# A change to a kernel

A Trainium2 kernel in raw Bass. Each change is traced through the code before it is run; then its result is given, and at the end why.

## The inputs

From the reference program:

~~~python
D_MODEL = 1024
BATCH = 1
SEQ = 512
DEPTH = 2
EPS = 1e-6
HEAD_DIM = 64
MIX_WIDTH = D_MODEL
N_GROUPS = 4
GROUP_WIDTH = MIX_WIDTH // N_GROUPS
POOL_WINDOWS = (2, 4, 8, 16)
POOL_GROUP = GROUP_WIDTH // len(POOL_WINDOWS)
SWA_Q_HEADS = GROUP_WIDTH // HEAD_DIM
SWA_KV_HEADS = 2
SWA_GQA = SWA_Q_HEADS // SWA_KV_HEADS
SWA_WINDOW = 128
SWA_BLOCK = SWA_WINDOW
CONV_WIDTH = 3
DIFF_HEADS = GROUP_WIDTH // HEAD_DIM
DIFF_QK_DIM = HEAD_DIM // 2
DIFF_V_DIM = HEAD_DIM
Q_BLOCK = 128
SPLITS = (GROUP_WIDTH,
          SWA_Q_HEADS * HEAD_DIM, SWA_KV_HEADS * HEAD_DIM, SWA_KV_HEADS * HEAD_DIM,
          GROUP_WIDTH, GROUP_WIDTH, GROUP_WIDTH,
          DIFF_HEADS * 2 * DIFF_QK_DIM, DIFF_HEADS * 2 * DIFF_QK_DIM, DIFF_HEADS * DIFF_V_DIM)
IN_PROJ_WIDTH = sum(SPLITS)
PEER_HEADS = 8
PEER_KEYS = 128
PEER_EXPERTS = PEER_KEYS * PEER_KEYS
PEER_QUERY_DIM = 256
PEER_HALF = PEER_QUERY_DIM // 2
PEER_TOPK = 16
PEER_TOKEN_BLOCK = 128
_drawn_inputs = setup_inputs
def setup_inputs(seed: int = 0) -> dict:
    key = jax.random.key(seed)
    ks = jax.random.split(key, 24)
    nrm = lambda k, shape, scale: jax.random.normal(k, shape, jnp.float32) * scale
    gain = lambda k, shape: 1.0 + 0.02 * jax.random.normal(k, shape, jnp.float32)
    L = DEPTH
    return {
        "x": nrm(ks[0], (BATCH, SEQ, D_MODEL), 1.0),
        "norm1_g": gain(ks[1], (L, D_MODEL)),
        "w_in": nrm(ks[2], (L, D_MODEL, IN_PROJ_WIDTH), D_MODEL ** -0.5),
        "w_pool": nrm(ks[3], (L, len(POOL_WINDOWS), POOL_GROUP, POOL_GROUP), POOL_GROUP ** -0.5),
        "swa_q_norm": gain(ks[4], (L, HEAD_DIM)),
        "swa_k_norm": gain(ks[5], (L, HEAD_DIM)),
        "swa_sinks": nrm(ks[6], (L, SWA_Q_HEADS), 1.0),
        "conv_w": nrm(ks[7], (L, CONV_WIDTH, GROUP_WIDTH), CONV_WIDTH ** -0.5),
        "diff_q_norm": gain(ks[8], (L, DIFF_QK_DIM)),
        "diff_k_norm": gain(ks[9], (L, DIFF_QK_DIM)),
        "lam_q1": nrm(ks[10], (L, DIFF_QK_DIM), 0.1),
        "lam_k1": nrm(ks[11], (L, DIFF_QK_DIM), 0.1),
        "lam_q2": nrm(ks[12], (L, DIFF_QK_DIM), 0.1),
        "lam_k2": nrm(ks[13], (L, DIFF_QK_DIM), 0.1),
        "out_norm_g": gain(ks[14], (L, MIX_WIDTH)),
        "w_out": nrm(ks[15], (L, MIX_WIDTH, D_MODEL), MIX_WIDTH ** -0.5),
        "norm2_g": gain(ks[16], (L, D_MODEL)),
        "w_query": nrm(ks[17], (L, D_MODEL, PEER_HEADS * PEER_QUERY_DIM), D_MODEL ** -0.5),
        "sub_keys": nrm(ks[18], (L, 2, PEER_KEYS, PEER_HALF), PEER_HALF ** -0.5),
        "peer_u": nrm(ks[19], (L, PEER_EXPERTS, D_MODEL), D_MODEL ** -0.5),
        "peer_v": nrm(ks[20], (L, PEER_EXPERTS, D_MODEL), PEER_HEADS ** -0.5),
    }
def setup_inputs(seed=0):
    import zlib
    import numpy as np
    out = dict(_drawn_inputs(seed))
    spreads = {}
    factors = {'swa_q_norm': 2.946,
     'swa_k_norm': 2.768,
     'swa_sinks': 8.0,
     'diff_q_norm': 2.854,
     'diff_k_norm': 2.723}
    for name, (base, spread) in spreads.items():
        noise = np.random.default_rng([zlib.crc32(name.encode()), seed]).standard_normal(out[name].shape)
        drawn = base * np.exp(spread * noise) if base else spread * noise
        out[name] = __import__('jax').numpy.asarray(drawn.astype(out[name].dtype))
    for name, factor in factors.items():
        out[name] = (out[name] * factor).astype(out[name].dtype)
    return out
~~~

## The kernel

This version passes the check below. Parts that the changes do not touch are left out, as marked.

~~~python
import math
from contextlib import ExitStack
from itertools import chain as chain_of
import numpy as np
import concourse.bass as bass
from concourse import mybir
DEPTH, SEQ, DM = 2, 512, 1024
P = 128
HALF = 256
TT = HALF // P
NBLK = 2 * DEPTH
KD = DM // P
EPS = 1e-6
PAD = 16
HEADS, TOPK, NKEYS = 8, 16, 128
CH = 4
CHUNKS = HEADS * TT * TOPK // CH
SLOTS = 10
NDIAG = 4
WS = 4
BIG = 3.0e38
MASK = -1.0e30
ZQB, ZKB, ZQD, ZKD = (0, 1), 2, (3, 4), (5, 6)
NORMED = 7
ZP, ZH, ZG, ZC = (7, 8), (9, 12), (10, 13), (11, 14)
NZ = 15
NV = 3
AHEAD = (4, 2)
MEANS_AT, CONV_AT = (2, 4), (6, 8)
POOL_AT = 9
WBLOCKS = NZ + NV + 8 + 16
ITEMS = 16
YORDER = (4, 5, 0, 1, 2, 3, 6, 7)
SP_G1, SP_G2, SP_OG, SP_QKG, SP_CONV, SP_SINK, SP_LAM = 0, 8, 16, 24, 31, 37, 41
SP_N = SP_LAM + 128
CC_ID, CC_O64, CC_O32, CC_DB, CC_DD, CC_IOTA, CC_INVW, CC_CORR, CC_SLI, CC_EPS, CC_ID64 = (
    0, 128, 256, 384, 640, 1152, 1168, 1170, 1202, 1206, 1207)
QUAD = 64
CC_N = CC_ID64 + QUAD
def slope(h):
    return 2.0 ** -(h + 1)
def lam_init(layer):
    return 0.8 - 0.6 * float(np.exp(-0.3 * layer))
def layout_jobs(half):
    jobs = [(("xT", t, h), "dve", None) for t in range(TT) for h in range(2)]
    for i in range(NORMED + NV):
        jobs.append((("z", i), "act", i) if i < NORMED else (("v", i - NORMED), "act", i))
        if 0 < i <= NORMED:
            jobs.append((("n", i - 1), "act", None))
    scores = lambda a: [(("s", a, k), "dve", None) for k in range(1 if a < 8 else 2)]
    ahead = AHEAD[half]
    for a in range(ahead):
        jobs += scores(a)
    for a in range(ITEMS + 1):
# ... lines 55 to 61 left out
            jobs.append((("z", NORMED + a), "act", NV + NORMED + a))
        if a == POOL_AT:
            jobs += [(("pool", j), "act", None) for j in range(2)]
        if a > POOL_AT:
            jobs.append((("y", a - POOL_AT - 1), "act", None))
    jobs += [(("y", i), "act", None) for i in range(ITEMS - POOL_AT, 8)]
    jobs += [(("out", i), "dve", NZ + NV + i) for i in range(8)]
    jobs += [(("x2T", t, h), "dve", None) for t in range(TT) for h in range(2)]
    for i in range(16):
# ... lines 71 to 75 left out
JOBS = [layout_jobs(half) for half in range(2)]
NJOBS = len(JOBS[0])
JOB_AT = [{name: n for n, (name, _, _) in enumerate(jobs)} for jobs in JOBS]
JOB_BY = {name: by for name, by, _ in JOBS[0]}
JOBS_OF = {by: sum(b == by for _, b, _ in JOBS[0]) for by in ("act", "dve")}
JOB_NTH = [{name: sum(b == by for _, b, _ in jobs[:n + 1]) for n, (name, by, _) in enumerate(jobs)} for jobs in JOBS]
W_JOB = {w: name for name, _, w in JOBS[0] if w is not None}
BANKS = 6
def work(half):
    return ([9, 6, 6] + [8] * (NORMED + NV) + [6] + [11] * 8 + [12 if half else 10] * (ITEMS - 7)
            + [10] * (8 - ITEMS + POOL_AT) + [8] * 8 + [9, 6, 6] + [8, 8, 2] * HEADS + [3] * 4)
SLICES = len(work(0))
TAIL = 3 * (HEADS - 1) + 4
def item(a, t0):
    swa = a < 8
    t, h = t0 + a % 8 // 4, a % 4
    return swa, t, h, (max(t - 1, 0) if swa else 0)
def build(nc, x_d, wall_d, small_d, consts_d, g2b_d, late_d, uv_d, out_d):
    f32, u32 = mybir.dt.float32, mybir.dt.uint32
    ALU, ACT, AX = mybir.AluOpType, mybir.ActivationFunctionType, mybir.AxisListType.X
    ctx = ExitStack()
    with ctx:
        def sb(name, *shape, dt=f32):
            return ctx.enter_context(nc.sbuf_tensor(name, [P, *shape], dt))
        def sem(name):
            return ctx.enter_context(nc.semaphore(name))
        x = sb("x", SEQ // P, DM)
        gather = sb("gather", SLOTS, 2 * DM)
        xnT = sb("xnT", KD, HALF)
        shared = sb("shared", 16 * HALF + 512)
# ... lines 106 to 113 left out
        yT = sb("yT", 8, HALF)
# ... lines 115 to 119 left out
        cc = sb("cc", CC_N)
        g2b = sb("g2b", DM)
        late = sb("late", 4, P)
        wpool, skt = late[:, 0:2, :], late[:, 2:4, :]
        sq = sb("sq", 2, HALF)
        sd = sb("sd", 2, HALF)
        pt_all = sb("pt", 1024)
        pt = [pt_all[:, :].rearrange("p (s k) -> p s k", s=n) for n in AHEAD]
# ... lines 128 to 160 left out
        bank = [ctx.enter_context(nc.psum_tensor(f"bank{i}", [P, 512], f32)) for i in range(BANKS)]
        ysum = ctx.enter_context(nc.psum_tensor("ysum", [P, DM], f32))
# ... lines 163 to 168 left out
        s_ready = sem("s_ready")
        s_done = {"act": sem("s_done_act"), "dve": sem("s_done_dve")}
# ... lines 171 to 173 left out
        s_sd = sem("s_sd")
        s_xn = sem("s_xn")
        s_sq = sem("s_sq")
        s_nrm = sem("s_nrm")
        s_pd = sem("s_pd")
        s_cv = sem("s_cv")
        s_nb = sem("s_nb")
# ... lines 181 to 195 left out
        s_out = sem("s_out")
        def ready(eng, m, name):
            eng.wait_ge(s_ready, m * NJOBS + JOB_AT[m % 2][name] + 1)
        def done(eng, m, name):
            by = JOB_BY[name]
            eng.wait_ge(s_done[by], m * JOBS_OF[by] + JOB_NTH[m % 2][name])
        def bank_of(m, name):
            return bank[(m * NJOBS + JOB_AT[m % 2][name]) % BANKS]
        ident = cc[:, CC_ID:CC_ID + P]
        ones64 = cc[:, CC_O64:CC_O64 + P]
        ones32 = cc[:, CC_O32:CC_O32 + P]
        eps = cc[:, CC_EPS:CC_EPS + 1]
        ident64 = cc[:, CC_ID64:CC_ID64 + QUAD]
        CONSTS = 16 * 2
        def zcol(layer, first):
            return small[:, layer, first:first + 1]
        def z_home(i, half):
            c = half * HALF
            if i == ZKB:
                return kB[:, c:c + HALF]
            if i in ZKD:
                return kD[:, i - ZKD[0], c:c + HALF]
            if i in ZP:
                return pT[:, i - ZP[0], PAD + c:PAD + c + HALF]
            order = ZQB + ZQD + ZH + ZG + ZC
            return zt[:, order.index(i), :]
        def head_start(mixer, ran=0):
            for _ in range(SLICES - TAIL - ran):
                next(mixer)
            return mixer
        def interleave(m, mixer, peer, first, slices_first=False):
# ... lines 227 to 253 left out
            def load_w(n):
                m, b = divmod(n, WBLOCKS)
                if n >= WS:
                    pm, pb = divmod(n - WS, WBLOCKS)
                    ready(sp, pm, W_JOB[pb])
                sp.dma_start(w[:, n % WS, :, :], wall_d[m // 2, b]).then_inc(s_w[n % WS], 16)
# ... lines 260 to 292 left out
        def mixer_pe(pe, m):
            layer, half = divmod(m, 2)
            t0 = half * TT
            def start(name):
                n = m * NJOBS + JOB_AT[half][name]
                if n >= BANKS:
                    pm, pj = divmod(n - BANKS, NJOBS)
                    done(pe, pm, JOBS[pm % 2][pj][0])
                return bank_of(m, name)
            def weights(b):
                n = m * WBLOCKS + b
                pe.wait_ge(s_w[n % WS], 16 * (n // WS + 1))
                return w[:, n % WS, :, :]
            def transposes(kind, which):
                yield
                for t in range(TT):
                    pe.wait_ge(s_xn, 4 * m + which + t + 1)
                    for h in range(2):
                        ps = start((kind, t, h))
                        for k in range(4):
                            d = 4 * h + k
                            mm = nc.tensor.transpose(ps[:, k * P:(k + 1) * P], xn[:, t, d * P:(d + 1) * P], ident)
                        mm.then_inc(s_ready, 1)
                    yield
            def project(name, b):
                wt = weights(b)
                ps = start(name)
                for d in range(KD):
                    mm = nc.tensor.matmul(ps[:, 0:HALF], wt[:, d, :], xnT[:, d, :], start=d == 0, stop=d == KD - 1)
                mm.then_inc(s_ready, 1)
            if m == 0:
                pe.wait_ge(s_const, CONSTS)
            yield from transposes("xT", 0)
            done(pe, m, ("xT", TT - 1, 1))
            for i in range(NORMED + NV):
                if i < NORMED:
                    project(("z", i), i)
                else:
                    wt = weights(i)
                    ps = start(("v", i - NORMED))
                    for t in range(TT):
                        for d in range(KD):
                            mm = nc.tensor.matmul(ps[:, t * P:(t + 1) * P], xnT[:, d, t * P:(t + 1) * P], wt[:, d, :],
                                                  start=d == 0, stop=d == KD - 1)
                    mm.then_inc(s_ready, 1)
                if 0 < i <= NORMED:
                    ps = start(("n", i - 1))
                    pe.wait_ge(s_sq, 15 * m + i)
                    nc.tensor.matmul(ps[:, 0:HALF], ones64 if i - 1 <= ZKB else ones32, sq[:, (15 * m + i - 1) % 2, :],
                                     start=True, stop=True).then_inc(s_ready, 1)
                yield
            ahead = AHEAD[half]
            at, ptb = sc[half], pt[half]
            def sum_squares(n):
                ps = start(("y", n))
                pe.wait_ge(s_sq, 15 * m + NORMED + n + 1)
                nc.tensor.matmul(ps[:, 0:HALF], ones64, sq[:, (15 * m + NORMED + n) % 2, :], start=True, stop=True)\
                    .then_inc(s_ready, 1)
            def attn_scores(a):
                swa, t, h, k0 = item(a, t0)
                tq, keys = (t - t0) * P, slice(k0 * P, (t + 1) * P)
                for mp in range(1 if swa else 2):
                    ps = start(("s", a, mp))
                    if swa:
                        rows = slice(64 * (h // 2), 64 * (h // 2) + 64)
                        q, k = zt[rows, h % 2, tq:tq + P], kB[rows, keys]
                    else:
                        row = 64 * (h % 2) + 32 * mp
                        rows = slice(row, row + 32)
                        q, k = zt[rows, 2 + h // 2, tq:tq + P], kD[rows, h // 2, keys]
                    nc.tensor.matmul(ps[:, 0:(t + 1 - k0) * P], q, k, start=True, stop=True).then_inc(s_ready, 1)
            pe.wait_ge(s_nrm, 15 * m + NORMED)
            for a in range(ahead):
                attn_scores(a)
            yield
            for a in range(ITEMS + 1):
                if a < ITEMS:
                    swa, t, h, k0 = item(a, t0)
                    ps = start(("t", a))
                    pe.wait_ge(s_pw, ITEMS * m + a + 1)
                    for b in range(t + 1 - k0):
                        mm = nc.tensor.transpose(ps[:, b * P:(b + 1) * P], at[:, a % ahead, 0, b * P:(b + 1) * P], ident)
                    mm.then_inc(s_ready, 1)
                    if a + ahead < ITEMS:
                        attn_scores(a + ahead)
                if a:
# ... lines 379 to 384 left out
                    for b in range(n):
                        mm = nc.tensor.matmul(ps[rows, 0:P], vAll[:, k0 + b, col:col + 64],
                                              ptb[:, (a - 1) % ahead, b * P:(b + 1) * P], start=b == 0, stop=b == n - 1)
                    mm.then_inc(s_ready, 1)
                if a < NZ - NORMED:
                    project(("z", NORMED + a), NV + NORMED + a)
                if a == POOL_AT:
                    pe.wait_ge(s_late, 16 * (layer + 1))
                    for j in range(2):
                        ps = start(("pool", j))
                        pe.wait_ge(s_pd, 2 * m + j + 1)
                        nc.tensor.matmul(ps[:, 0:HALF], wpool[:, j, :], pd[:, j, :], start=True, stop=True)\
                            .then_inc(s_ready, 1)
                if a > POOL_AT:
                    sum_squares(a - POOL_AT - 1)
                yield
            for n in range(ITEMS - POOL_AT, 8):
                sum_squares(n)
                yield
            pe.wait_ge(s_nrm, 15 * m + 13)
            for i in range(8):
                wt = weights(NZ + NV + i)
                ps = start(("out", i))
                for t in range(TT):
                    for n, c in enumerate(YORDER):
                        if i == t == 0 and n == 6:
                            pe.wait_ge(s_nrm, 15 * m + 15)
                        mm = nc.tensor.matmul(ps[:, t * P:(t + 1) * P], yT[:, c, t * P:(t + 1) * P], wt[:, c, :],
                                              start=n == 0, stop=n == 7)
                mm.then_inc(s_ready, 1)
                yield
            yield from transposes("x2T", 2)
            done(pe, m, ("x2T", TT - 1, 1))
            def key_scores(t, h):
                ps = start(("sk", t, h))
                done(pe, m, ("q", 2 * h + 1))
                for k in range(2):
                    hc = 2 * h + k
                    mm = nc.tensor.matmul(ps[:, k * P:(k + 1) * P], qT[:, hc, t * P:(t + 1) * P],
                                          skt[:, k, :], start=True, stop=True)
                mm.then_inc(s_ready, 1)
# ... lines 426 to 449 left out
        def peer_pe(pe, m):
            for c in range(CHUNKS):
                chunk_pe(pe, m * CHUNKS + c)
                yield
        @block.tensor
        def _(pe):
            first = head_start(mixer_pe(pe, 0))
            for m in range(NBLK):
                interleave(m, lambda n: mixer_pe(pe, n), peer_pe(pe, m), first, slices_first=True)
        def mixer_act(act, m):
# ... lines 460 to 462 left out
            def x_rms(which):
                for t in range(TT):
                    if m == 0 and which == 0:
                        act.wait_ge(s_xin[t], 16)
                    nc.scalar.activation(xn[:, t, :], x[:, t0 + t, :], ACT.Square, accum_out=ss[:, which + t:which + t + 1])\
                        .then_inc(s_actc, 1)
                    actc[0] += 1
                    act.wait_ge(s_actc, actc[0])
                    nc.scalar.activation(sdv[:, which + t:which + t + 1], ss[:, which + t:which + t + 1], ACT.Sqrt,
                                         bias=eps, scale=mean).then_inc(s_sd, 1)
                for _ in range(TT + 1):
                    yield
            def square(n, src):
                nn = 15 * m + n
                if nn >= 2:
                    pm, pn = divmod(nn - 2, 15)
                    ready(act, pm, ("n", pn) if pn < NORMED else ("y", pn - NORMED))
                nc.scalar.activation(sq[:, nn % 2, :], src, ACT.Square).then_inc(s_sq, 1)
            def root(name, n, width):
                nn = 15 * m + n
                ready(act, m, name)
                if nn >= 2:
                    act.wait_ge(s_nrm, nn - 1)
                nc.scalar.activation(sd[:, nn % 2, :], bank_of(m, name)[:, 0:HALF], ACT.Sqrt, bias=eps,
                                     scale=1.0 / width).then_inc(s_done["act"], 1)
            def empty(name, out, in_):
                ready(act, m, name)
                nc.scalar.activation(out, in_, ACT.Copy).then_inc(s_done["act"], 1)
            if m == 0:
                act.wait_ge(s_const, CONSTS)
# ... lines 493 to 499 left out
            for i in range(NORMED + NV):
                if i < NORMED:
                    empty(("z", i), z_home(i, half), bank_of(m, ("z", i))[:, 0:HALF])
                    done(act, m, ("z", i))
                    square(i, z_home(i, half))
                else:
                    empty(("v", i - NORMED), vAll[:, t0:t0 + TT, (i - NORMED) * P:(i - NORMED + 1) * P],
                          bank_of(m, ("v", i - NORMED))[:, 0:HALF].rearrange("p (t c) -> p t c", t=TT))
                if 0 < i <= NORMED:
                    root(("n", i - 1), i - 1, 64 if i - 1 <= ZKB else 32)
                yield
            ahead = AHEAD[half]
            at, ptb = sc[half], pt[half]
# ... lines 513 to 515 left out
            def square_y(n):
                if n in complete:
                    complete[n]()
                square(NORMED + n, yT[:, YORDER[n], :])
            def attn_exp(a):
                swa, t, h, k0 = item(a, t0)
                s, cols = a % ahead, (t + 1 - k0) * P
                act.wait_ge(s_nb, ITEMS * m + a + 1)
                scale = (64 ** -0.5) * slope(h) if swa else (32 ** -0.5) * slope(4 + h)
                for mp in range(1 if swa else 2):
                    e = nc.scalar.activation(at[:, s, mp, 0:cols], at[:, s, mp, 0:cols], ACT.Exp,
                                             bias=st[:, s, 2 + mp:3 + mp], scale=scale,
                                             accum_out=st[:, s, 4 + mp:5 + mp])
                if swa:
                    e = nc.scalar.activation(st[:, s, 6:7], small[:, layer, SP_SINK + h:SP_SINK + h + 1], ACT.Exp,
                                             bias=st[:, s, 2:3])
                e.then_inc(s_ex, 1)
# ... lines 533 to 537 left out
            for a in range(ITEMS + 1):
                if a < ITEMS:
# ... lines 540 to 544 left out
                    nc.scalar.activation(ptb[:, a % ahead, 0:cols], bank_of(m, ("t", a))[:, 0:cols], ACT.Copy)\
                        .then_inc(s_done["act"], 1)
                if a:
                    swa, t, h, k0 = item(a - 1, t0)
# ... lines 549 to 554 left out
                if a == POOL_AT:
                    for j in range(2):
                        empty(("pool", j), yT[:, j, :], bank_of(m, ("pool", j))[:, 0:HALF])
                if a > POOL_AT:
                    root(("y", a - POOL_AT - 1), NORMED + a - POOL_AT - 1, 64)
                if a >= POOL_AT:
                    square_y(a - POOL_AT)
                if half and a + ahead < ITEMS:
                    attn_exp(a + ahead)
                yield
            for n in range(ITEMS - POOL_AT, 8):
                if n + 1 < 8:
                    square_y(n + 1)
                root(("y", n), NORMED + n, 64)
                yield
            for i in range(8):
                yield
            done(act, m, ("out", 7))
            yield from x_rms(2)
            def key_scores(t, h):
                if m:
                    act.wait_ge(s_idx, TT * HEADS * (m - 1) + HEADS * t + h + 1)
                empty(("sk", t, h), scores[:, t, 2 * h:2 * h + 2, :],
                      bank_of(m, ("sk", t, h))[:, 0:2 * NKEYS].rearrange("p (c k) -> p c k", c=2))
# ... lines 579 to 588 left out
        def gate_exp(act, g):
            act.wait_ge(s_gm, g + 1)
            nc.scalar.activation(gate_e[:, :], best_v[:, :], ACT.Exp, bias=neg_best[:, :],
                                 accum_out=gate_s[:, 0:1]).then_inc(s_ge, 1)
        def last_diagonals(act, c):
            for j in range(CH):
                n, k = c * CH + j, c % 4 * CH + j
                act.wait_ge(s_hlast, j + 1)
                nc.scalar.activation(gel[:, c % 2, j:j + 1], hdot[:, c % 2, j:j + 1], ACT.Gelu).then_inc(s_gl, 1)
                act.wait_ge(s_gl, c + j + 1)
                nc.scalar.activation(amp[:, c % 2, j:j + 1], gel[:, c % 2, j:j + 1], ACT.Copy,
                                     scale=gate[:, c // 4 % 2, k:k + 1]).then_inc(s_a, 1)
                act.wait_ge(s_a, n + 1)
                act.wait_ge(s_yc, n - NDIAG + 1)
                nc.scalar.activation(diag[:, n % NDIAG, :], ident64, ACT.Copy, scale=amp[:, c % 2, j:j + 1]).then_inc(s_dg, 1)
# ... lines 604 to 619 left out
        def peer_act(act, m):
            for c in range(CHUNKS):
                if m * CHUNKS + c == NBLK * CHUNKS - 1:
                    last_diagonals(act, m * CHUNKS + c)
                else:
                    diagonals(act, m * CHUNKS + c)
                g = m * TT * HEADS + c // 4 + 1
                if c % 4 == 1 and g < NBLK * TT * HEADS:
                    gate_exp(act, g)
                yield
# ... lines 630 to 632 left out
        def _(act):
            mixer = mixer_act(act, 0)
            next(mixer)
            act.wait_ge(s_lsum, 1)
            nc.scalar.activation(lam_e[:, :, :], lam_s[:, :, :], ACT.Exp).then_inc(s_lexp, 1)
            first = head_start(mixer, 1)
            gate_exp(act, 0)
            for m in range(NBLK):
                interleave(m, lambda n: mixer_act(act, n), peer_act(act, m), first)
        V = nc.vector
        chained = [0]
        def chain(dve, ins):
            chained[0] += 1
            ins.then_inc(s_chain, 1)
            dve.wait_ge(s_chain, chained[0])
        def mixer_dve(dve, m):
            layer, half = divmod(m, 2)
            t0 = half * TT
            def normalise_x(which, kind, gain, rr):
                for t in range(TT):
                    dve.wait_ge(s_sd, 4 * m + which + t + 1)
                    chain(dve, V.reciprocal(rr[t], sdv[:, which + t:which + t + 1]))
                    V.tensor_scalar(xn[:, t, :], x[:, t0 + t, :], rr[t], None, ALU.mult).then_inc(s_xn, 1)
                yield
                for t in range(TT):
                    for h in range(2):
                        ready(dve, m, (kind, t, h))
                        V.tensor_tensor(
                            xnT[:, 4 * h:4 * h + 4, t * P:(t + 1) * P],
                            bank_of(m, (kind, t, h))[:, :].rearrange("p (k c) -> p k c", k=4),
                            small[:, layer, gain + 4 * h:gain + 4 * h + 4].unsqueeze(2).to_broadcast([P, 4, P]),
                            ALU.mult).then_inc(s_done["dve"], 1)
                    yield
            def normalise(n, tile, gain):
                nn = 15 * m + n
                done(dve, m, ("n", n) if n < NORMED else ("y", n - NORMED))
                chain(dve, V.reciprocal(sd[:, nn % 2, :], sd[:, nn % 2, :]))
                V.scalar_tensor_tensor(tile, tile, gain, sd[:, nn % 2, :], ALU.mult, ALU.mult).then_inc(s_nrm, 1)
            if m == 0:
                for t in range(TT):
                    dve.wait_ge(s_xin[t], 16)
# ... lines 674 to 676 left out
                dve.wait_ge(s_x, 2 * m - 2)
            yield from normalise_x(0, "xT", SP_G1, [r1[:, t:t + 1] for t in range(TT)])
            for i in range(NORMED + NV):
                if 0 < i <= NORMED:
                    normalise(i - 1, z_home(i - 1, half), zcol(layer, SP_QKG + i - 1))
                yield
            ahead = AHEAD[half]
            at = sc[half]
            def attn_bias(a):
                swa, t, h, k0 = item(a, t0)
                s, cols = a % ahead, (t + 1 - k0) * P
                scale = (64 ** -0.5) * slope(h) if swa else (32 ** -0.5) * slope(4 + h)
                for mp in range(1 if swa else 2):
                    ready(dve, m, ("s", a, mp))
                    bias = cc[:, CC_DB + 256 - cols:CC_DB + 256] if swa else cc[:, CC_DD + 512 - cols:CC_DD + 512]
                    V.tensor_tensor_reduce(out=at[:, s, mp, 0:cols], in0=bank_of(m, ("s", a, mp))[:, 0:cols], in1=bias,
                                           scale=1.0, scalar=-BIG, op0=ALU.add, op1=ALU.max,
                                           accum_out=st[:, s, mp:mp + 1]).then_inc(s_done["dve"], 1)
                done(dve, m, ("s", a, 0 if swa else 1))
                if swa:
                    chain(dve, V.tensor_scalar(st[:, s, 0:1], st[:, s, 0:1], scale, None, ALU.mult))
                    chain(dve, V.tensor_tensor(st[:, s, 0:1], st[:, s, 0:1],
                                               small[:, layer, SP_SINK + h:SP_SINK + h + 1], ALU.max))
                    V.tensor_scalar(st[:, s, 2:3], st[:, s, 0:1], -1.0, None, ALU.mult).then_inc(s_nb, 1)
                else:
                    V.tensor_scalar(st[:, s, 2:4], st[:, s, 0:2], -scale, None, ALU.mult).then_inc(s_nb, 1)
            def attn_weights(a):
                swa, t, h, k0 = item(a, t0)
                s, cols = a % ahead, (t + 1 - k0) * P
                dve.wait_ge(s_ex, ITEMS * m + a + 1)
                if swa:
                    chain(dve, V.tensor_tensor(st[:, s, 7:8], st[:, s, 4:5], st[:, s, 6:7], ALU.add))
                    chain(dve, V.reciprocal(st[:, s, 8:9], st[:, s, 7:8]))
                    V.tensor_scalar(at[:, s, 0, 0:cols], at[:, s, 0, 0:cols], st[:, s, 8:9], None, ALU.mult)\
                        .then_inc(s_pw, 1)
                else:
                    chain(dve, V.reciprocal(st[:, s, 8:10], st[:, s, 4:6]))
                    chain(dve, V.tensor_tensor(st[:, s, 10:11], st[:, s, 9:10], neg_lam[:, layer:layer + 1], ALU.mult))
                    chain(dve, V.tensor_scalar(at[:, s, 0, 0:cols], at[:, s, 0, 0:cols], st[:, s, 8:9], None, ALU.mult))
                    V.scalar_tensor_tensor(at[:, s, 0, 0:cols], at[:, s, 1, 0:cols], st[:, s, 10:11],
                                           at[:, s, 0, 0:cols], ALU.mult, ALU.add).then_inc(s_pw, 1)
# ... lines 718 to 747 left out
            def conv_tile(j):
                done(dve, m, ("z", ZC[j]))
                hh, gg, cg = (z_home(z[j], half) for z in (ZH, ZG, ZC))
                yc = yT[:, 4 + j, :]
                chain(dve, V.tensor_tensor(cT[:, j, PAD + c0:PAD + c0 + HALF], cg, hh, ALU.mult))
                tap = [cT[:, j, PAD + c0 - 2 + k:PAD + c0 - 2 + k + HALF] for k in range(3)]
                wc = [zcol(layer, SP_CONV + 2 * k + j) for k in range(3)]
                chain(dve, V.tensor_scalar(yc, tap[0], wc[0], None, ALU.mult))
                chain(dve, V.scalar_tensor_tensor(yc, tap[1], wc[1], yc, ALU.mult, ALU.add))
                chain(dve, V.scalar_tensor_tensor(yc, tap[2], wc[2], yc, ALU.mult, ALU.add))
                V.tensor_tensor(yc, yc, gg, ALU.mult).then_inc(s_cv, 1)
            def normalise_y(n):
                normalise(NORMED + n, yT[:, YORDER[n], :], zcol(layer, SP_OG + YORDER[n]))
            for a in range(ahead):
                attn_bias(a)
            attn_weights(0)
            yield
            for a in range(ITEMS + 1):
# ... lines 766 to 773 left out
                    conv_tile(CONV_AT.index(a))
                if half and a + 1 < ITEMS:
                    attn_weights(a + 1)
                if a > POOL_AT:
                    normalise_y(a - POOL_AT - 1)
                yield
            for n in range(ITEMS - POOL_AT, 8):
                normalise_y(n)
                yield
            for i in range(8):
                ready(dve, m, ("out", i))
                V.tensor_tensor(x[:, t0:t0 + TT, i * P:(i + 1) * P],
                                bank_of(m, ("out", i))[:, 0:HALF].rearrange("p (t c) -> p t c", t=TT),
                                x[:, t0:t0 + TT, i * P:(i + 1) * P], ALU.add).then_inc(s_done["dve"], 1)
                yield
            done(dve, m, ("out", 7))
# ... lines 790 to 792 left out
        def top16(dve, vals, spare, tv, ti):
            chain(dve, V.max(tv[:, 0:8], vals))
            V.max_index(ti[:, 0:8], tv[:, 0:8], vals)
            chain(dve, V.match_replace(spare, tv[:, 0:8], vals, -BIG))
            chain(dve, V.max(tv[:, 8:16], spare))
            chain(dve, V.max_index(ti[:, 8:16], tv[:, 8:16], spare))
        def route_keys(dve, m, head):
            t, h = divmod(head, HEADS)
            done(dve, m, ("sk", t, h))
            for c in range(2):
                top16(dve, scores[:, t, 2 * h + c, :], sc2[:, c, :], top_v[:, c, :], top_i[:, c, :])
            V.tensor_copy(top_f[:, :, :], top_i[:, :, :])
            chain(dve, V.tensor_tensor(cand[:, :, :], top_v[:, 0, :].unsqueeze(2).to_broadcast([P, TOPK, TOPK]),
                                       top_v[:, 1, :].unsqueeze(1).to_broadcast([P, TOPK, TOPK]), ALU.add))
# ... lines 807 to 825 left out
        def route_gate(dve, m, head):
            g = m * TT * HEADS + head
            dve.wait_ge(s_ge, g + 1)
            if g >= 2:
                dve.wait_ge(s_a, (g - 1) * TOPK)
            chain(dve, V.reciprocal(gate_s[:, 1:2], gate_s[:, 0:1]))
            V.tensor_scalar(gate[:, g % 2, :], gate_e[:, :], gate_s[:, 1:2], None, ALU.mult).then_inc(s_gate, 1)
        def peer_dve(dve, m):
            layer = m // 2
            def add_tile(tg):
                dve.wait_ge(s_yc, (tg + 1) * HEADS * TOPK)
                t = tg % (SEQ // P)
                for q in range(2):
                    for hf in range(2):
                        toks, outs = (slice(QUAD * i, QUAD * (i + 1)) for i in (q, hf))
                        part = x[toks, t, hf * 512:(hf + 1) * 512]
                        e = V.tensor_tensor(part, ysum[outs, q * 512:(q + 1) * 512], part, ALU.add)
                        if q == hf == 1:
                            e.then_inc(s_x, 1)
# ... lines 845 to 910 left out
def columns():
    a, qb, kb, vb, h, b, c, qd, kd, vd = np.cumsum([0, 256, 256, 128, 128, 256, 256, 256, 256, 256])
    r = np.arange
    heads = lambda first, hs: np.concatenate([first + 64 * h + r(64) for h in hs])
    tiles = [heads(qb, (0, 2)), heads(qb, (1, 3)), kb + r(128), qd + r(128), qd + 128 + r(128),
             kd + r(128), kd + 128 + r(128), vb + r(128), vd + r(128), vd + 128 + r(128),
             a + r(128), a + 128 + r(128)]
    for j in range(2):
        tiles += [first + 128 * j + r(128) for first in (h, b, c)]
    return np.concatenate(tiles)
def layout_weights(w_in, w_out, w_query):
    both = np.concatenate([w_in[:, :, columns()], w_out, w_query], axis=2)
    tiled = both.reshape(DEPTH, KD, P, WBLOCKS, P)
    return np.ascontiguousarray(tiled.transpose(0, 3, 2, 1, 4))
def layout_small(i):
    out = np.zeros((P, DEPTH, SP_N), np.float32)
    for l in range(DEPTH):
# ... lines 928 to 931 left out
        for n, name in enumerate(["swa_q_norm"] * 2 + ["swa_k_norm"] + ["diff_q_norm"] * 2 + ["diff_k_norm"] * 2):
            g = i[name][l]
            s[:, SP_QKG + n] = np.tile(g, P // g.size)
# ... lines 935 to 940 left out
def layout_consts():
    c = np.zeros((P, CC_N), np.float32)
    q = np.arange(P)[:, None]
    c[:, CC_ID:CC_ID + P] = np.eye(P)
    c[:, CC_O64:CC_O64 + P] = q // 64 == np.arange(P)[None] // 64
    c[:, CC_O32:CC_O32 + P] = q // 32 == np.arange(P)[None] // 32
    dist = q + 128 - np.arange(256)[None]
    c[:, CC_DB:CC_DB + 256] = np.where((dist >= 0) & (dist < 128), -dist * math.sqrt(64), MASK)
    dist = q + 384 - np.arange(512)[None]
# ... lines 950 to 957 left out
    for rows, base in ((slice(0, 64), 0), (slice(64, 128), 1)):
# ... lines 959 to 964 left out
def kernel(**inputs):
# ... lines 966 to 984 left out
    aps = [nc.dram_tensor(n, a.shape, mybir.dt.from_np(a.dtype), kind="ExternalInput").ap() for n, a in arrays.items()]
    out = nc.dram_tensor("y_out", (SEQ, DM), mybir.dt.float32, kind="ExternalOutput").ap()
# ... lines 987 to 990 left out
~~~

## The check

Each version is built for the chip and then run in the instruction-level simulator with its race detector on. The run must end, and the outputs must be finite and agree with the reference within bounds. A version can fail by a data race, a semaphore race, a deadlock, NaN or inf, wrong values, a read of memory that it has not written, or a refusal by the build. The simulator fills memory that was never written with NaN and refuses most reads of bytes that still belong to an earlier tile.

## Change 1, to the kernel above

~~~diff
--- before.py
+++ after.py
@@ -28,15 +28,25 @@
 AHEAD = (4, 2)
 MEANS_AT, CONV_AT = (2, 4), (6, 8)
 POOL_AT = 9
+YSQ_AT = {9: (0, 1), 10: (2, 3), 11: (4, 5), 15: (6,), 16: (7,)}
+YSUM_AT = 12
+YA = 6
 WBLOCKS = NZ + NV + 8 + 16
 ITEMS = 16
 YORDER = (4, 5, 0, 1, 2, 3, 6, 7)
 SP_G1, SP_G2, SP_OG, SP_QKG, SP_CONV, SP_SINK, SP_LAM = 0, 8, 16, 24, 31, 37, 41
 SP_N = SP_LAM + 128
-CC_ID, CC_O64, CC_O32, CC_DB, CC_DD, CC_IOTA, CC_INVW, CC_CORR, CC_SLI, CC_EPS, CC_ID64 = (
-    0, 128, 256, 384, 640, 1152, 1168, 1170, 1202, 1206, 1207)
+CC_ID, CC_DB, CC_DD, CC_IOTA, CC_INVW, CC_CORR, CC_SLI, CC_EPS, CC_ID64 = (
+    0, 128, 384, 896, 912, 914, 946, 950, 951)
 QUAD = 64
-CC_N = CC_ID64 + QUAD
+GROUPS = 32
+CC_S64 = CC_ID64 + QUAD
+CC_S32 = CC_S64 + P + 30
+CC_SPREAD = CC_S32 + P + 28
+CC_N = CC_SPREAD + 4 * P
+def norm_rows(n):
+    n64 = n if n <= ZKB else n - NORMED
+    return (2 * n64, 2) if n <= ZKB or n >= NORMED else (6 + 4 * (n - ZKB - 1), 4)
 def slope(h):
     return 2.0 ** -(h + 1)
 def lam_init(layer):
@@ -45,8 +55,9 @@
     jobs = [(("xT", t, h), "dve", None) for t in range(TT) for h in range(2)]
     for i in range(NORMED + NV):
         jobs.append((("z", i), "act", i) if i < NORMED else (("v", i - NORMED), "act", i))
-        if 0 < i <= NORMED:
-            jobs.append((("n", i - 1), "act", None))
+        if i == NORMED:
+            jobs.append((("zs", 0), "act", None))
+    jobs += [(("zb", j), "dve", None) for j in range(4)]
     scores = lambda a: [(("s", a, k), "dve", None) for k in range(1 if a < 8 else 2)]
     ahead = AHEAD[half]
     for a in range(ahead):
@@ -62,9 +73,11 @@
             jobs.append((("z", NORMED + a), "act", NV + NORMED + a))
         if a == POOL_AT:
             jobs += [(("pool", j), "act", None) for j in range(2)]
-        if a > POOL_AT:
-            jobs.append((("y", a - POOL_AT - 1), "act", None))
-    jobs += [(("y", i), "act", None) for i in range(ITEMS - POOL_AT, 8)]
+        if a == YSUM_AT:
+            jobs.append((("ys", 0), "act", None))
+        if a == YSUM_AT + 2:
+            jobs += [(("yb", j), "dve", None) for j in range(3)]
+    jobs += [(("ys", 1), "act", None), (("yb", 3), "dve", None)]
     jobs += [(("out", i), "dve", NZ + NV + i) for i in range(8)]
     jobs += [(("x2T", t, h), "dve", None) for t in range(TT) for h in range(2)]
     for i in range(16):
@@ -82,8 +95,8 @@
 W_JOB = {w: name for name, _, w in JOBS[0] if w is not None}
 BANKS = 6
 def work(half):
-    return ([9, 6, 6] + [8] * (NORMED + NV) + [6] + [11] * 8 + [12 if half else 10] * (ITEMS - 7)
-            + [10] * (8 - ITEMS + POOL_AT) + [8] * 8 + [9, 6, 6] + [8, 8, 2] * HEADS + [3] * 4)
+    return ([9, 6, 6] + [6] * NORMED + [8, 6, 12] + [6] + [11] * 8 + [12 if half else 10] * (ITEMS - 7)
+            + [6] * 2 + [8] * 8 + [9, 6, 6] + [8, 8, 2] * HEADS + [3] * 4)
 SLICES = len(work(0))
 TAIL = 3 * (HEADS - 1) + 4
 def item(a, t0):
@@ -121,7 +134,8 @@
         g2b = sb("g2b", DM)
         late = sb("late", 4, P)
         wpool, skt = late[:, 0:2, :], late[:, 2:4, :]
-        sq = sb("sq", 2, HALF)
+        sq_z = shared[:, 10 * HALF:(10 + NORMED) * HALF].rearrange("p (i t) -> p i t", t=HALF)
+        sq_y = xnT
         sd = sb("sd", 2, HALF)
         pt_all = sb("pt", 1024)
         pt = [pt_all[:, :].rearrange("p (s k) -> p s k", s=n) for n in AHEAD]
@@ -174,7 +188,7 @@
         s_sd = sem("s_sd")
         s_xn = sem("s_xn")
         s_sq = sem("s_sq")
-        s_nrm = sem("s_nrm")
+        s_root = sem("s_root")
         s_pd = sem("s_pd")
         s_cv = sem("s_cv")
         s_nb = sem("s_nb")
@@ -202,8 +216,6 @@
         def bank_of(m, name):
             return bank[(m * NJOBS + JOB_AT[m % 2][name]) % BANKS]
         ident = cc[:, CC_ID:CC_ID + P]
-        ones64 = cc[:, CC_O64:CC_O64 + P]
-        ones32 = cc[:, CC_O32:CC_O32 + P]
         eps = cc[:, CC_EPS:CC_EPS + 1]
         ident64 = cc[:, CC_ID64:CC_ID64 + QUAD]
         CONSTS = 16 * 2
@@ -320,6 +332,25 @@
                 for d in range(KD):
                     mm = nc.tensor.matmul(ps[:, 0:HALF], wt[:, d, :], xnT[:, d, :], start=d == 0, stop=d == KD - 1)
                 mm.then_inc(s_ready, 1)
+            def sum_squares(name, tiles):
+                ps = start(name)
+                for n in tiles:
+                    pe.wait_ge(s_sq, 15 * m + n + 1)
+                    row, groups = norm_rows(n)
+                    first = CC_S64 + 30 - row if groups == 2 else CC_S32 + 28 - row
+                    mm = nc.tensor.matmul(ps[:, 0:HALF], cc[:, first:first + P],
+                                          sq_z[:, n, :] if n < NORMED else sq_y[:, n - NORMED, :],
+                                          start=n == tiles[0], stop=n == tiles[-1])
+                mm.then_inc(s_ready, 1)
+            def spread(name, group, tiles):
+                ps = start(name)
+                pe.wait_ge(s_root, group)
+                for n in tiles:
+                    rows = slice(GROUPS * (n % 4), GROUPS * (n % 4) + GROUPS)
+                    mm = nc.tensor.matmul(ps[:, (n - tiles[0]) * HALF:(n - tiles[0] + 1) * HALF],
+                                          cc[rows, CC_SPREAD + n // 4 * P:CC_SPREAD + (n // 4 + 1) * P],
+                                          sd[rows, (group - 1) % 2, :], start=True, stop=True)
+                mm.then_inc(s_ready, 1)
             if m == 0:
                 pe.wait_ge(s_const, CONSTS)
             yield from transposes("xT", 0)
@@ -335,19 +366,14 @@
                             mm = nc.tensor.matmul(ps[:, t * P:(t + 1) * P], xnT[:, d, t * P:(t + 1) * P], wt[:, d, :],
                                                   start=d == 0, stop=d == KD - 1)
                     mm.then_inc(s_ready, 1)
-                if 0 < i <= NORMED:
-                    ps = start(("n", i - 1))
-                    pe.wait_ge(s_sq, 15 * m + i)
-                    nc.tensor.matmul(ps[:, 0:HALF], ones64 if i - 1 <= ZKB else ones32, sq[:, (15 * m + i - 1) % 2, :],
-                                     start=True, stop=True).then_inc(s_ready, 1)
+                if i == NORMED:
+                    sum_squares(("zs", 0), range(NORMED))
+                if i == NORMED + NV - 1:
+                    for j in range(4):
+                        spread(("zb", j), 3 * m + 1, range(2 * j, min(2 * j + 2, NORMED)))
                 yield
             ahead = AHEAD[half]
             at, ptb = sc[half], pt[half]
-            def sum_squares(n):
-                ps = start(("y", n))
-                pe.wait_ge(s_sq, 15 * m + NORMED + n + 1)
-                nc.tensor.matmul(ps[:, 0:HALF], ones64, sq[:, (15 * m + NORMED + n) % 2, :], start=True, stop=True)\
-                    .then_inc(s_ready, 1)
             def attn_scores(a):
                 swa, t, h, k0 = item(a, t0)
                 tq, keys = (t - t0) * P, slice(k0 * P, (t + 1) * P)
@@ -361,7 +387,7 @@
                         rows = slice(row, row + 32)
                         q, k = zt[rows, 2 + h // 2, tq:tq + P], kD[rows, h // 2, keys]
                     nc.tensor.matmul(ps[:, 0:(t + 1 - k0) * P], q, k, start=True, stop=True).then_inc(s_ready, 1)
-            pe.wait_ge(s_nrm, 15 * m + NORMED)
+            done(pe, m, ("zb", 3))
             for a in range(ahead):
                 attn_scores(a)
             yield
@@ -395,20 +421,24 @@
                         pe.wait_ge(s_pd, 2 * m + j + 1)
                         nc.tensor.matmul(ps[:, 0:HALF], wpool[:, j, :], pd[:, j, :], start=True, stop=True)\
                             .then_inc(s_ready, 1)
-                if a > POOL_AT:
-                    sum_squares(a - POOL_AT - 1)
-                yield
-            for n in range(ITEMS - POOL_AT, 8):
-                sum_squares(n)
-                yield
-            pe.wait_ge(s_nrm, 15 * m + 13)
+                if a == YSUM_AT:
+                    sum_squares(("ys", 0), range(NORMED, NORMED + YA))
+                if a == YSUM_AT + 2:
+                    for j in range(3):
+                        spread(("yb", j), 3 * m + 2, range(NORMED + 2 * j, NORMED + 2 * j + 2))
+                yield
+            sum_squares(("ys", 1), range(NORMED + YA, NORMED + 8))
+            yield
+            spread(("yb", 3), 3 * m + 3, range(NORMED + YA, NORMED + 8))
+            yield
+            done(pe, m, ("yb", 2))
             for i in range(8):
                 wt = weights(NZ + NV + i)
                 ps = start(("out", i))
                 for t in range(TT):
                     for n, c in enumerate(YORDER):
                         if i == t == 0 and n == 6:
-                            pe.wait_ge(s_nrm, 15 * m + 15)
+                            done(pe, m, ("yb", 3))
                         mm = nc.tensor.matmul(ps[:, t * P:(t + 1) * P], yT[:, c, t * P:(t + 1) * P], wt[:, c, :],
                                               start=n == 0, stop=n == 7)
                 mm.then_inc(s_ready, 1)
@@ -472,19 +502,15 @@
                                          bias=eps, scale=mean).then_inc(s_sd, 1)
                 for _ in range(TT + 1):
                     yield
-            def square(n, src):
-                nn = 15 * m + n
-                if nn >= 2:
-                    pm, pn = divmod(nn - 2, 15)
-                    ready(act, pm, ("n", pn) if pn < NORMED else ("y", pn - NORMED))
-                nc.scalar.activation(sq[:, nn % 2, :], src, ACT.Square).then_inc(s_sq, 1)
-            def root(name, n, width):
-                nn = 15 * m + n
+            def square(n, dst, src):
+                nc.scalar.activation(dst, src, ACT.Square).then_inc(s_sq, 1)
+            def root(name, group):
                 ready(act, m, name)
-                if nn >= 2:
-                    act.wait_ge(s_nrm, nn - 1)
-                nc.scalar.activation(sd[:, nn % 2, :], bank_of(m, name)[:, 0:HALF], ACT.Sqrt, bias=eps,
-                                     scale=1.0 / width).then_inc(s_done["act"], 1)
+                if group >= 2:
+                    pm, pg = divmod(group - 2, 3)
+                    ready(act, pm, (("zb", 3), ("yb", 2), ("yb", 3))[pg])
+                nc.scalar.activation(sd[:, group % 2, :], bank_of(m, name)[:, 0:HALF], ACT.Sqrt, bias=eps)\
+                    .then_inc(s_done["act"], 1)
             def empty(name, out, in_):
                 ready(act, m, name)
                 nc.scalar.activation(out, in_, ACT.Copy).then_inc(s_done["act"], 1)
@@ -501,12 +527,12 @@
                 if i < NORMED:
                     empty(("z", i), z_home(i, half), bank_of(m, ("z", i))[:, 0:HALF])
                     done(act, m, ("z", i))
-                    square(i, z_home(i, half))
+                    square(i, sq_z[:, i, :], z_home(i, half))
                 else:
                     empty(("v", i - NORMED), vAll[:, t0:t0 + TT, (i - NORMED) * P:(i - NORMED + 1) * P],
                           bank_of(m, ("v", i - NORMED))[:, 0:HALF].rearrange("p (t c) -> p t c", t=TT))
-                if 0 < i <= NORMED:
-                    root(("n", i - 1), i - 1, 64 if i - 1 <= ZKB else 32)
+                if i == NORMED:
+                    root(("zs", 0), 3 * m)
                 yield
             ahead = AHEAD[half]
             at, ptb = sc[half], pt[half]
@@ -516,7 +542,7 @@
             def square_y(n):
                 if n in complete:
                     complete[n]()
-                square(NORMED + n, yT[:, YORDER[n], :])
+                square(NORMED + n, sq_y[:, n, :], yT[:, YORDER[n], :])
             def attn_exp(a):
                 swa, t, h, k0 = item(a, t0)
                 s, cols = a % ahead, (t + 1 - k0) * P
@@ -555,18 +581,16 @@
                 if a == POOL_AT:
                     for j in range(2):
                         empty(("pool", j), yT[:, j, :], bank_of(m, ("pool", j))[:, 0:HALF])
-                if a > POOL_AT:
-                    root(("y", a - POOL_AT - 1), NORMED + a - POOL_AT - 1, 64)
-                if a >= POOL_AT:
-                    square_y(a - POOL_AT)
+                for n in YSQ_AT.get(a, ()):
+                    square_y(n)
+                if a == YSUM_AT:
+                    root(("ys", 0), 3 * m + 1)
                 if half and a + ahead < ITEMS:
                     attn_exp(a + ahead)
                 yield
-            for n in range(ITEMS - POOL_AT, 8):
-                if n + 1 < 8:
-                    square_y(n + 1)
-                root(("y", n), NORMED + n, 64)
-                yield
+            root(("ys", 1), 3 * m + 2)
+            yield
+            yield
             for i in range(8):
                 yield
             done(act, m, ("out", 7))
@@ -663,11 +687,21 @@
                             small[:, layer, gain + 4 * h:gain + 4 * h + 4].unsqueeze(2).to_broadcast([P, 4, P]),
                             ALU.mult).then_inc(s_done["dve"], 1)
                     yield
-            def normalise(n, tile, gain):
-                nn = 15 * m + n
-                done(dve, m, ("n", n) if n < NORMED else ("y", n - NORMED))
-                chain(dve, V.reciprocal(sd[:, nn % 2, :], sd[:, nn % 2, :]))
-                V.scalar_tensor_tensor(tile, tile, gain, sd[:, nn % 2, :], ALU.mult, ALU.mult).then_inc(s_nrm, 1)
+            def reciprocal_root(name, group):
+                done(dve, m, name)
+                V.reciprocal(sd[:, group % 2, :], sd[:, group % 2, :]).then_inc(s_root, 1)
+            def normalise(name, tiles):
+                ready(dve, m, name)
+                for n, (tile, gain) in enumerate(tiles):
+                    e = V.scalar_tensor_tensor(tile, tile, gain, bank_of(m, name)[:, n * HALF:(n + 1) * HALF],
+                                               ALU.mult, ALU.mult)
+                e.then_inc(s_done["dve"], 1)
+            def normalise_z(j):
+                normalise(("zb", j), [(z_home(i, half), zcol(layer, SP_QKG + i))
+                                      for i in range(2 * j, min(2 * j + 2, NORMED))])
+            def normalise_y(j):
+                normalise(("yb", j), [(yT[:, YORDER[n], :], zcol(layer, SP_OG + YORDER[n]))
+                                      for n in (2 * j, 2 * j + 1)])
             if m == 0:
                 for t in range(TT):
                     dve.wait_ge(s_xin[t], 16)
@@ -677,8 +711,11 @@
                 dve.wait_ge(s_x, 2 * m - 2)
             yield from normalise_x(0, "xT", SP_G1, [r1[:, t:t + 1] for t in range(TT)])
             for i in range(NORMED + NV):
-                if 0 < i <= NORMED:
-                    normalise(i - 1, z_home(i - 1, half), zcol(layer, SP_QKG + i - 1))
+                if i == NORMED + 1:
+                    reciprocal_root(("zs", 0), 3 * m)
+                if i == NORMED + NV - 1:
+                    for j in range(4):
+                        normalise_z(j)
                 yield
             ahead = AHEAD[half]
             at = sc[half]
@@ -756,8 +793,6 @@
                 chain(dve, V.scalar_tensor_tensor(yc, tap[1], wc[1], yc, ALU.mult, ALU.add))
                 chain(dve, V.scalar_tensor_tensor(yc, tap[2], wc[2], yc, ALU.mult, ALU.add))
                 V.tensor_tensor(yc, yc, gg, ALU.mult).then_inc(s_cv, 1)
-            def normalise_y(n):
-                normalise(NORMED + n, yT[:, YORDER[n], :], zcol(layer, SP_OG + YORDER[n]))
             for a in range(ahead):
                 attn_bias(a)
             attn_weights(0)
@@ -774,12 +809,16 @@
                     conv_tile(CONV_AT.index(a))
                 if half and a + 1 < ITEMS:
                     attn_weights(a + 1)
-                if a > POOL_AT:
-                    normalise_y(a - POOL_AT - 1)
-                yield
-            for n in range(ITEMS - POOL_AT, 8):
-                normalise_y(n)
-                yield
+                if a == YSUM_AT + 1:
+                    reciprocal_root(("ys", 0), 3 * m + 1)
+                if a == YSUM_AT + 2:
+                    for j in range(3):
+                        normalise_y(j)
+                yield
+            reciprocal_root(("ys", 1), 3 * m + 2)
+            yield
+            normalise_y(3)
+            yield
             for i in range(8):
                 ready(dve, m, ("out", i))
                 V.tensor_tensor(x[:, t0:t0 + TT, i * P:(i + 1) * P],
@@ -942,8 +981,13 @@
     c = np.zeros((P, CC_N), np.float32)
     q = np.arange(P)[:, None]
     c[:, CC_ID:CC_ID + P] = np.eye(P)
-    c[:, CC_O64:CC_O64 + P] = q // 64 == np.arange(P)[None] // 64
-    c[:, CC_O32:CC_O32 + P] = q // 32 == np.arange(P)[None] // 32
+    c[:, CC_S64:CC_S32] = np.where((np.arange(P + 30)[None] - 30) % GROUPS == q // 64, 1 / 64, 0)
+    c[:, CC_S32:CC_SPREAD] = np.where((np.arange(P + 28)[None] - 28) % GROUPS == q // 32, 1 / 32, 0)
+    for n in range(NORMED + 8):
+        row, groups = norm_rows(n)
+        for g in range(groups):
+            cols = slice(CC_SPREAD + n // 4 * P + g * P // groups, CC_SPREAD + n // 4 * P + (g + 1) * P // groups)
+            c[GROUPS * (n % 4) + row + g, cols] = 1.0
     dist = q + 128 - np.arange(256)[None]
     c[:, CC_DB:CC_DB + 256] = np.where((dist >= 0) & (dist < 128), -dist * math.sqrt(64), MASK)
     dist = q + 384 - np.arange(512)[None]
~~~

### Trace

1. The hunks, in order.
- Constants: `YSQ_AT`, `YSUM_AT`, `YA`; the `CC_*` offsets are repacked; `CC_S64`, `CC_S32`, `CC_SPREAD` and `norm_rows` are added.
- Jobs: `n` and `y` become `zs`, `zb` 0-3, `ys` 0-1 and `yb` 0-3. `work` changes.
- Buffers: `sq` goes. `sq_z` lies in `shared`, and `sq_y` is `xnT`.
- Semaphores: `s_nrm` goes and `s_root` comes.
- PE: `sum_squares` accumulates 7, 6 or 2 tiles in one bank. `spread` does one or two matmuls with K=32 in one bank.
- ACT: squares go to the new homes, with three roots per block into `sd`.
- DVE: three reciprocals of `sd`, then products that read PSUM.
- Constants data: selectors and spread rows.

2. Constant offsets. IOTA 896+16=912, INVW 914, CORR 946, SLI 950, EPS 951, ID64 ends at 1015=`CC_S64`. S32 is 1173, SPREAD 1329 and `CC_N` 1841. Nothing overlaps. Growth is 570 words (2280 B) less 2048 B for `sq`, a net 232 B; the total cannot be formed.

3. Selectors. Does row `row+g` receive group g? For S64 the slice starts at 30-row, so column c is nonzero where (c-row)%32 == q//64. That holds at c=row+g in all four 32-row copies. n=2 gives rows 4,5; n=3 gives 6..9; n=6 gives 18..21; n=14 gives 14,15. First offsets run 16..30 for S64 and 10..22 for S32, inside both widths. The weights 1/64 and 1/32 replace the removed `scale`. All 128 rows are written, and unused ones hold sqrt(eps), whose reciprocal is about 1000. It is finite and meets a zero weight. The numbers close.

4. Spread data. n=0 uses chunk 0 rows 0-31, n=7 uses chunk 1 rows 96-127, and n=14 uses chunk 3 rows 64-95. Both operands take the same `rows`, starting at 0/32/64/96, as the legal tile starts require.

5. Ring order. Block jobs: xT 0-3, z 4-10, v0 11, zs 12, v1 13, v2 14, zb 15-18. PE issues v0 then zs at i=7, and v2 then zb at i=9. `start(("zb", 3))` waits for job 12, emptied by ACT at i=7. At the end the order is yb0-2, t15, o14, o15, ys1, yb3: ys1 waits for yb0 and yb3 for yb1, both DVE work of a=14. A middle case is ys0 at a=12, half 1, which waits for the second map of s13, an earlier DVE slice. (`o` here stands for the output job whose name is left out.) ACT and DVE take their jobs in the list's order, so the nth counts agree.

6. `s_root` and `sd`. Groups 3m, 3m+1, 3m+2 bring the count to 3m+1, 3m+2, 3m+3, the very values `spread` waits for. It reads `(group - 1) % 2`, the slot just written. For group 3, `divmod(1,3)` gives (0,1), so ACT waits for yb2 of block 0, the last reader of slot 1. Group 2 waits for zb3. Closed by `ready(act, pm, ...)`.

7. `s_sq`. Squares go 0..6, then n=0..7 at a=9,9,10,10,11,11,15,16: 15 per block, in order. ys0 needs 15m+13, reached at a=11; ys1 needs 15m+15, reached at a=16. The `complete` closures are left out. n=7 still comes at a=16, while n=1..5 move earlier, and the hooks remain keyed by n.

8. `sq_y` over `xnT`. Could ACT overwrite what PE still reads? The last z projection is at a=7. At a=9 ACT calls `empty(("pool", j)...)` before its first y square, and pool's ready follows z14 on PE, so the reads are over. DVE's x2T write waits for `ready`, which PE raises after ys1. This closes.

9. `sq_z` in `shared`, elements 2560..4352 of 4608. The maps of `zt`, `sc` and `qT` are left out. ACT's square i waits for z_i, which follows PE's `done(pe, m, ("xT", TT - 1, 1))`. That DVE increment comes after all earlier DVE mixer work, and PE's own prior reads precede it. Within the block DVE writes score tiles only after a score ready, issued after zs. Any such alias closes.

10. Removed waits. PE's waits on `s_nrm` become `done` of zb3, yb2 and yb3, each attached to the last product. DVE's z products follow `done` of zs and `ready` of zb, so z copies and squares are complete. Each product has one PSUM tensor input, which is legal. Slices after the loop are two on every engine, matching `[6] * 2`. No cycle appears.

11. PSUM within `sum_squares`: `start` is true only on the first tile, and all use K=128, so accumulation is sound. In `spread` both matmuls have `start=True`, on columns 0-255 and 256-511. The second clears bits but nothing accumulates later, so the values stand.

12. Who else touches that bank during `spread`? For zb0, n=0 is `rows` 0-31 into `ps[:, 0:256]`, and n=1 is `rows` 32-63 into `ps[:, 256:512]`. These are different row tiles of the array, the same 2 KiB bank and all four quadrants. Is there something between them? The loop holds only matmuls; the single increment is after the last, and no wait stands inside. The pairs (2,3), (4,5), (7,8), (9,10), (11,12) and (13,14) also change row tile inside one bank.

13. Does PE queue order close it? The Trainium skill's page "TensorE: Matmul & The Clock Gate" says row tiles run concurrently, starting about 4 ns apart, with in-order completion. Completion order does not separate streams of 256 columns. The page "PSUM — Partial Sum Buffer" says different row tiles may not access one bank at the same time, that software must keep them apart, and that disjoint columns do not help. The old kernel's narrow score matmuls each take their own bank through `start`. `add_tile` reads `ysum` with the token half choosing the bank and the output half choosing the partitions, a layout that would keep row tiles in separate banks; `chunk_pe` itself is left out. No printed line closes the new pair.

14. Weighing. Arithmetic, ring, root counts, aliases and slice counts all close. The remaining fault is the pair of adjacent row tiles in one bank, met first at zb0 of block 0 and repeated in every block. Its values would be right if the two were serialised, so a checker that treats PE as one ordered stream would let it pass. The forecast is a PSUM bank conflict at `spread`, held with moderate confidence.

Verdict before the run: it fails with a data race (chance of passing: 46 in 100).

### Result

The version failed with a data race.

~~~text
PsumBankConflict: PSUM bank conflict (core 0): PE WRITE(bank3) and the earlier PE WRITE(bank3) both use PSUM bank 3, partitions 0-31, and nothing orders them: the earlier instruction is PE instruction #128 and engine PE is only synchronized with PE instructions through #95. PSUM collision: two Tensor Engine matmuls from different row tiles (stationary operands at SBUF partitions 0 and 32, tiling mode 32x128) write the same PSUM bank quadrant (partitions 0-127 and 0-127) without ordering. The PE array runs different row tiles of one tiling mode concurrently; on trn2 this is NRT error 1004 (PSUM_COLLISION) at 4 or more fp32 columns per matmul and silently wrong sums at 1-2 columns.
Prior Instruction I-4717 :  PE Matmult wait:S[s_root]>=1 out=[dt.float32@bank3_set:[[512, 128], [1, 256]]] in=[dt.float32@sd_set:[[512, 32], [1, 256]], dt.float32@cc_set+1329:[[1841, 32], [1, 128]]] start_tensor_calc=True stop_tensor_calc=True tile_size=(32, 128) tile_position=(0, 0) 
Current Instruction I-4718 :  PE Matmult out=[dt.float32@bank3_set+256:[[512, 128], [1, 256]]] in=[dt.float32@sd_set+16384:[[512, 32], [1, 256]], dt.float32@cc_set+60241:[[1841, 32], [1, 128]]] start_tensor_calc=True stop_tensor_calc=True tile_size=(32, 128) tile_position=(32, 0)  update:S[s_ready]++1
~~~

## Trying a fix

Step 12 found it. `bank3` is job 15, `("zb", 0)`; I-4717 is `n=0`, stationary `cc_set+1329`. I-4718 is `n=1`: 60241 is 32*1841+1329, the same columns at partition 32. Each pair in `spread` must share one row tile and differ in column chunk.

~~~diff
--- before.py
+++ after.py
@@ -48,4 +48,6 @@
     n64 = n if n <= ZKB else n - NORMED
     return (2 * n64, 2) if n <= ZKB or n >= NORMED else (6 + 4 * (n - ZKB - 1), 4)
+def spread_slot(n):
+    return divmod(n if n < NORMED else n + 1, 4)
 def slope(h):
     return 2.0 ** -(h + 1)
@@ -347,7 +349,8 @@
                 pe.wait_ge(s_root, group)
                 for n in tiles:
-                    rows = slice(GROUPS * (n % 4), GROUPS * (n % 4) + GROUPS)
+                    tile, chunk = spread_slot(n)
+                    rows = slice(GROUPS * tile, GROUPS * tile + GROUPS)
                     mm = nc.tensor.matmul(ps[:, (n - tiles[0]) * HALF:(n - tiles[0] + 1) * HALF],
-                                          cc[rows, CC_SPREAD + n // 4 * P:CC_SPREAD + (n // 4 + 1) * P],
+                                          cc[rows, CC_SPREAD + chunk * P:CC_SPREAD + (chunk + 1) * P],
                                           sd[rows, (group - 1) % 2, :], start=True, stop=True)
                 mm.then_inc(s_ready, 1)
@@ -986,7 +989,8 @@
     for n in range(NORMED + 8):
         row, groups = norm_rows(n)
+        tile, chunk = spread_slot(n)
         for g in range(groups):
-            cols = slice(CC_SPREAD + n // 4 * P + g * P // groups, CC_SPREAD + n // 4 * P + (g + 1) * P // groups)
-            c[GROUPS * (n % 4) + row + g, cols] = 1.0
+            cols = slice(CC_SPREAD + chunk * P + g * P // groups, CC_SPREAD + chunk * P + (g + 1) * P // groups)
+            c[GROUPS * tile + row + g, cols] = 1.0
     dist = q + 128 - np.arange(256)[None]
     c[:, CC_DB:CC_DB + 256] = np.where((dist >= 0) & (dist < 128), -dist * math.sqrt(64), MASK)
~~~

Tiles 0-6 take slots 0-6 and tiles 7-14 take slots 8-15, so every pair falls in one group of four, hence one row tile. The 16 slots fit the existing four chunks, and `CC_N` stays 1841. `sd` repeats its group rows in all four quadrants, so the products keep their values. Counts and waits are unchanged. The left-out `complete` hooks and buffer maps, untested past block 0's first `spread`, remain the chief risk; success is likely. Chance of passing: 82 in 100.

The patched version passed the check.

The run confirms that the row-tile pair was the only fault the check met, and that selectors, root groups and left-out hooks pass together; it was not run on a chip. The patch cures the fault: the operands of both matmuls of every pair now start at the same partition, so no `spread` writes its bank from two row tiles. "Each pair in `spread` must share one row tile" is too strong: separate banks, or a real wait between the two matmuls, would also do.

## Why change 1 failed

The deciding rule stands in the message and on the Trainium skill's page "PSUM — Partial Sum Buffer": different row tiles of one tiling mode may not write one bank and quadrant at the same time, even at disjoint columns. Before the change each norm sum was one matmul with K=128 in its own bank. A chip would be harmed: at 256 columns the message gives error 1004.

The trace in hindsight. Steps 12 and 13 decided it: they found two row tiles in one bank, with no wait between them, and the rule that completion order does not help. The recount agrees: `n % 4` differs in all seven two-tile spreads, (0,1) through (13,14), and `("zb", 3)` has only n=6. The 570 words of growth, the selector offsets and the root groups also hold. Steps 5, 7 and 9 rest partly on left-out lines: the job order, the `complete` hooks and the maps in `shared`. The patched version passes with those parts unchanged, so the simulator did not object to them. Step 14's doubt, whether PE is treated as one ordered stream, is settled: this checker does not treat it so.

To carry over. When a change adds matmuls with K of 64 or less that write the same PSUM bank, compare the start partitions of their operands.
